# A change to a kernel

A Trainium2 kernel in raw Bass for eight cores. Each change is traced through the code before it is run; then its result is given, and at the end why.

## The inputs

From the reference program:

~~~python
D_MODEL = 1024
BATCH = 8
SEQ = 2048
DEPTH = 1
DEC_BATCH = 16
DEC_SEQ = 16
PAST_LEN = 4096
CHUNK = 64
WINDOW = 128
WIN_CHUNKS = WINDOW // CHUNK
N_HEADS = 16
N_KV_HEADS = 4
HEAD_DIM = 64
GROUP_REP = N_HEADS // N_KV_HEADS
ATTN_WIDTH = N_HEADS * HEAD_DIM
KV_WIDTH = N_KV_HEADS * HEAD_DIM
POOL_WINDOWS = (2, 4, 8, 16)
N_POOL_GROUPS = len(POOL_WINDOWS)
POOL_WIDTH = D_MODEL
POOL_GROUP = POOL_WIDTH // N_POOL_GROUPS
POOL_HIST = max(POOL_WINDOWS) - 1
N_BUCKETS = 32
MAX_DISTANCE = 128
EPS = 1e-6
NEG_INF = -1e30
SPLIT_SIZES = (ATTN_WIDTH, KV_WIDTH, KV_WIDTH, ATTN_WIDTH, POOL_WIDTH, POOL_WIDTH, D_MODEL, D_MODEL)
IN_WIDTH = sum(SPLIT_SIZES)
def setup_inputs(seed: int = 0) -> dict:
    key = jax.random.key(seed)
    ks = jax.random.split(key, 16)
    def nrm(k, shape, scale):
        return jax.random.normal(k, shape, jnp.float32) * scale
    return {
        "x_prompt": nrm(ks[0], (BATCH, SEQ, D_MODEL), 1.0),
        "x_sample": nrm(ks[1], (DEC_BATCH, DEC_SEQ, D_MODEL), 1.0),
        "state_attn_k": nrm(ks[2], (DEPTH, DEC_BATCH, WINDOW, N_KV_HEADS, HEAD_DIM), 1.0),
        "state_attn_v": nrm(ks[3], (DEPTH, DEC_BATCH, WINDOW, N_KV_HEADS, HEAD_DIM), 1.0),
        "state_pool": nrm(ks[4], (DEPTH, DEC_BATCH, POOL_HIST, POOL_WIDTH), 1.0),
        "norm_gain": 1.0 + nrm(ks[5], (DEPTH, D_MODEL), 0.1),
        "w_in": nrm(ks[6], (DEPTH, D_MODEL, IN_WIDTH), D_MODEL ** -0.5),
        "q_norm_gain": 1.0 + nrm(ks[7], (DEPTH, HEAD_DIM), 0.1),
        "k_norm_gain": 1.0 + nrm(ks[8], (DEPTH, HEAD_DIM), 0.1),
        "attn_sinks": nrm(ks[9], (DEPTH, N_HEADS), 1.0),
        "rel_bias": nrm(ks[10], (N_BUCKETS, N_HEADS), 0.5),
        "pool_w": nrm(ks[11], (DEPTH, N_POOL_GROUPS, POOL_GROUP, POOL_GROUP), POOL_GROUP ** -0.5),
        "pool_scale": 1.0 + nrm(ks[12], (DEPTH, POOL_WIDTH), 0.1),
        "w_attn_br": nrm(ks[13], (DEPTH, ATTN_WIDTH, D_MODEL), ATTN_WIDTH ** -0.5),
        "w_pool_br": nrm(ks[14], (DEPTH, POOL_WIDTH, D_MODEL), POOL_WIDTH ** -0.5),
        "w_out": nrm(ks[15], (DEPTH, D_MODEL, D_MODEL), D_MODEL ** -0.5),
    }
~~~

## The kernel

This version passes the check below. Parts that the changes do not touch are left out, as marked.

~~~python
from contextlib import ExitStack
import math
import numpy as np
import concourse.bass as bass
import concourse.mybir as mybir
from concourse.bass_utils import run_bass_kernel_spmd
F32 = mybir.dt.float32
BF16 = mybir.dt.bfloat16
ALU = mybir.AluOpType
AF = mybir.ActivationFunctionType
NCORES = 8
SEQ = 2048
D = 1024
NT = SEQ // 128
NTOK = SEQ + 32
# ... lines 16 to 35 stand in the diff
    return slice(t * 128, min((t + 1) * 128, NTOK))
class Banks:
# ... lines 38 to 40 left out
    def rot(self, lo, n):
        self.i += 1
        return self.use(lo + self.i % n)
    def use(self, b):
        self.n[b] += 1
        return (b, self.n[b])
def plan():
    bk = Banks()
# ... lines 49 to 73 stand in the diff
    for c in range(NCH):
        nxt = NEW_TILES[c + 1] if c + 1 < NCH else []
        old = NEW_TILES[c][3:] if c == 0 else NEW_TILES[c]
        for n, (typ, i) in enumerate([("k", 0), ("k", 1), ("q", 0), ("q", 1), ("q", 2), ("q", 3)]):
            unit(typ, i, c)
            for t in nxt[n:n + 1]:
                step("xa", t)
            for t in old[n:n + 1]:
                values(t)
            if n >= 2:
# ... lines 84 to 130 stand in the diff
        if t == 0 and kt == 0:
            return
        bs = []
        for _ in range(2):
# ... lines 135 to 168 stand in the diff
    def din(name, shape):
        return nc.dram_tensor(name, shape, F32, kind="ExternalInput").ap()
    def dout(name, shape):
        return nc.dram_tensor(name, shape, F32, kind="ExternalOutput").ap()
    x = din("x", [NTOK, D])
    xT = din("xT", [10, 128, 4 * CH])
    wts = din("wts", [NBLK, 128, 1024])
# ... lines 176 to 185 left out
    yT = dout("yT", [10, 128, 4 * CH])
# ... lines 187 to 191 left out
    po = dout("po", [128, 8, 3, 15])
    scr = nc.dram_tensor("scr", [16, 128 * 384], F32, kind="Internal").ap()
    steps = plan()
    with ExitStack() as es:
        def sb(name, shape, dt):
            return es.enter_context(nc.sbuf_tensor(name, shape, dt))
        def sem(name):
            return es.enter_context(nc.semaphore(name))
        hT = sb("hT", [128, 8, NTOK], BF16)
        qm = sb("qm", [128, 8, NTOK], BF16)
# ... lines 202 to 207 stand in the diff
        invc = sb("invc", [128, 8, 16], F32)
        esink = sb("esink", [128, 8], F32)
        st = sb("st", [128, NT + 1, 4], F32)
        pout = sb("pout", [128, 8, 3, 15], F32)
# ... lines 212 to 219 stand in the diff
            o = off[0]
            off[0] += n_f32
            return arena[:, o:o + n_f32]
        kT = carve(2080).bitcast(BF16).rearrange("p (b n) -> p b n", b=2)
        vv = carve(2304).bitcast(BF16).rearrange("p (t c) -> p t c", t=18)
        E = carve(2048).bitcast(BF16).rearrange("p (a h q) -> p a h q", a=2, h=16)
        kTst = carve(256).bitcast(BF16).rearrange("p (s b k) -> p s b k", s=2, b=2)
# ... lines 227 to 242 stand in the diff
        hp = gaf[:, 0:2048].bitcast(BF16).rearrange("p (i c) -> p i c", i=4)
        junk = gaf[:, 2048:2560].bitcast(BF16)
# ... lines 245 to 254 left out
        pb = [es.enter_context(nc.psum_tensor("pb%d" % i, [128, 512], F32)) for i in range(8)]
        filled = [sem("filled%d" % i) for i in range(8)]
# ... lines 257 to 264 stand in the diff
        inv_in = sem("inv_in")
        cm_in = sem("cm_in")
        ones_done = sem("ones_done")
        gain_done = sem("gain_done")
        esink_done = sem("esink_done")
        stat = sem("stat")
        hp_done = sem("hp_done")
# ... lines 272 to 278 left out
        e_exp = sem("e_exp")
        e_done = sem("e_done")
        st_in = sem("st_in")
        hist_sem = sem("hist_sem")
        o_state = sem("o_state")
        pt_full = sem("pt_full")
        rd_done = sem("rd_done")
        o_done = sem("o_done")
        ain = sem("ain")
        halo = sem("halo")
        sums = sem("sums")
        pu_mix = sem("pu_mix")
        po_done = sem("po_done")
        po_sent = sem("po_sent")
        mTd = sem("mTd")
        block = es.enter_context(nc.Block())
        at = {}
        for kind, a, banks, blocks in steps:
            at[(kind,) + a] = banks
        def full(key, i=-1):
            b, u = at[key][i]
            return filled[b], u
# ... lines 301 to 317 stand in the diff
                n_score[a] = len(owner)
                owner += [a[0:3], a[0:3]]
        def ring_block(blk):
# ... lines 321 to 323 left out
        def key_tile(t, sq, kb, kt, hf):
# ... lines 325 to 329 left out
            if kt == 0:
                return kTst[h, sq, kb, :], vst[:, sq, g], 128
            return kT[h, kb, SEQ + 16 * sq:SEQ + 16 * sq + 16], vv[0:16, NT + sq, g], 16
        NX = NT + 1
# ... lines 334 to 339 stand in the diff
                x_load(e, t)
            e.dma_start(out=pars[:, :], in_=par).then_inc(par_in, 16)
# ... lines 342 to 345 left out
            e.dma_start(out=invc[:, :, :], in_=cINV.rearrange("p (a b) -> p a b", a=8)).then_inc(inv_in, 16)
            for kind, a, banks, blocks in steps:
# ... lines 348 to 352 left out
                elif kind == "toeplitz":
# ... lines 354 to 364 left out
                    e.dma_start(out=kn, in_=kf).then_inc(kv_sent, 16)
                    e.wait_ge(vo_done, 3)
# ... lines 367 to 434 stand in the diff
                        if c < NCH - 1:
# ... lines 436 to 449 stand in the diff
                        e.wait_ge(sums, ns)
                        e.tensor_tensor(out=A[:, :, 8:L], in0=B[:, :, 8:L], in1=B[:, :, 4:L - 4], op=ALU.add).then_inc(sums, 1)
                        ns += 1
                    if w >= 16:
                        e.wait_ge(sums, ns)
                        e.tensor_tensor(out=B[:, :, 16:L], in0=A[:, :, 16:L], in1=A[:, :, 8:L - 8], op=ALU.add).then_inc(sums, 1)
                        ns += 1
                    if c == 0:
                        F = A if g in (0, 2) else B
# ... lines 459 to 474 stand in the diff
            e.dma_start(out=g_row, in_=ng).then_inc(gain_in, 16)
            for kind, a, banks, blocks in steps:
                if kind == "gain":
                    for i in range(2):
                        b, u = banks[i]
                        e.wait_ge(filled[b], u)
                        e.activation(out=gain_bc[:, i * 512:(i + 1) * 512], in_=pb[b][:, :], func=AF.Copy).then_inc(emptied[b], 1)
# ... lines 482 to 503 left out
                elif kind == "qb":
# ... lines 505 to 507 left out
                    if i > 4:
                        e.wait_ge(*gone(("qa",) + units[i - 5]))
                    e.activation(out=rst[:, i % 4, :], in_=pb[b][:, 0:CH], func=AF.Ln, bias=EPS).then_inc(emptied[b], 1)
                    e.wait_ge(emptied[b], u)
                    e.activation(out=rst[:, i % 4, :], in_=rst[:, i % 4, :], func=AF.Exp, scale=-0.5).then_inc(rs_done, 1)
                elif kind == "gate":
# ... lines 514 to 520 stand in the diff
                    dst = (ga if typ == "ag" else gp)[:, i, cols(c)]
                    e.activation(out=dst, in_=pb[b][:, 0:CH], func=AF.Silu).then_inc(emptied[b], 1)
                elif kind == "bias":
                    for i, (ab, hh) in enumerate(((0, 0), (0, 1), (1, 0), (1, 1))):
                        e.wait_ge(toe, 16 * 4)
                        e.activation(out=E[:, ab, hh * 8:(hh + 1) * 8, :].rearrange("p h q -> p (h q)"), in_=est[:, i, :], func=AF.Exp).then_inc(e_exp, 1)
                elif kind == "sc":
                    t, sq, kb, kt = a
                    q0, nq = item_shape(t, sq)
                    for hf in range(2):
                        b, u = banks[hf]
# ... lines 532 to 540 stand in the diff
                    b, u = banks[1]
                    n_n += 1
                    e.wait_ge(filled[b], u)
# ... lines 544 to 551 left out
                    ins.then_inc(emptied[b], 1)
                    e.wait_ge(emptied[b], u)
                    e.activation(out=ds[:, 0:4 * nq], in_=ds[:, 0:4 * nq], func=AF.Exp, scale=-1.0).then_inc(rd_done, 1)
                elif kind == "pu":
# ... lines 556 to 564 stand in the diff
                    Uj = U[:, it % 3, j, :]
                    if c < NCH - 1:
                        e.activation(out=Uj[:, 16:16 + CH], in_=pb[b][:, 0:CH], func=AF.Copy).then_inc(emptied[b], 1)
# ... lines 568 to 592 stand in the diff
            for kind, a, banks, blocks in steps:
                if kind == "xa":
# ... lines 595 to 609 left out
                elif kind == "v":
                    t, sq = a
# ... lines 612 to 618 left out
                elif kind == "qb":
                    typ, i, c = a
# ... lines 621 to 628 left out
                    dst = kT[:, i, cols(c)] if typ == "k" else qm[:, i, cols(c)]
# ... lines 630 to 635 left out
                elif kind == "sc":
                    t, sq, kb, kt = a
                    q0, nq = item_shape(t, sq)
                    for hf in range(2):
                        b, u = banks[hf]
                        n = n_score[a] + hf
                        nk = key_tile(t, sq, kb, kt, hf)[2]
                        g = 2 * kb + hf
                        e.wait_ge(emptied[b], u)
# ... lines 645 to 651 stand in the diff
                    q0, nq = item_shape(t, sq)
                    b, u = banks[0]
# ... lines 654 to 656 left out
                    e.tensor_tensor(out=ds, in0=pb[b][:, 0:4 * nq], in1=ds, op=ALU.mult).then_inc(emptied[b], 1)
                    e.wait_ge(emptied[b], u)
                    if n_n == 1:
# ... lines 660 to 669 stand in the diff
                    n = CH if c < NCH - 1 else 384
                    ins = e.scalar_tensor_tensor(out=mixed[:, it % 2, :, 0:n], in0=F[:, :, 16:16 + n], scalar=1.0 / w, in1=U[:, it % 3, :, 16:16 + n], op0=ALU.mult, op1=ALU.subtract)
                    if c == NCH - 1:
# ... lines 673 to 676 left out
                    ins.then_inc(pu_mix, 1)
                elif kind == "pool":
                    it, g, c = a
                    for ob in range(2):
                        b, u = banks[ob]
                        blk = 2 * g + ob
# ... lines 683 to 688 stand in the diff
                        b, u = banks[w]
                        e.wait_ge(filled[b], u)
                        e.wait_ge(*gone(("gm", jb, c), w))
                        if n_m >= 2:
                            e.wait_ge(mTd, n_m - 1)
                        e.scalar_tensor_tensor(out=tt[:, n_m % 2, w, :], in0=th[:, n_m % 2, w, :], scalar=1.0, in1=pb[b][:, 0:CH], op0=ALU.add, op1=ALU.mult).then_inc(emptied[b], 1)
                    n_m += 1
# ... lines 696 to 705 stand in the diff
            ready = set()
            def weights(blocks):
                for blk in blocks:
                    if blk not in ready:
                        ready.add(blk)
                        e.wait_ge(w_in[number[blk] % RING], 16 * (number[blk] // RING + 1))
            def project(bank, blk, src, c):
                wb = ring_block(blk)
                b, u = bank
                if u > 1:
                    e.wait_ge(emptied[b], u - 1)
                for kc in range(8):
                    ins = e.matmul(pb[b][:, 0:CH], lhsT=wb[:, kc, :], rhs=src[:, kc, cols(c)], start=(kc == 0), stop=(kc == 7))
                ins.then_inc(filled[b], 1)
            n_q = 0
            for kind, a, banks, blocks in steps:
# ... lines 722 to 733 left out
                elif kind == "xb":
# ... lines 735 to 744 left out
                    ins.then_inc(filled[b], 1)
                elif kind == "qa":
                    typ, i, c = a
                    weights(blocks)
# ... lines 749 to 755 stand in the diff
                    e.wait_ge(sq_done, n_q)
                    if u > 1:
                        e.wait_ge(emptied[b], u - 1)
                    e.matmul(pb[b][:, 0:CH], lhsT=bd_bf, rhs=sqr[:, n_q % 4, :], start=True, stop=True).then_inc(filled[b], 1)
                elif kind == "v":
                    t, sq = a
# ... lines 762 to 764 left out
                    weights(blocks)
                    if t < 3:
                        e.wait_ge(*gone(("xb", t)))
# ... lines 768 to 780 stand in the diff
                    if t == 0 and kb == 0:
                        e.wait_ge(*gone(("qa",) + units[-1]))
                        e.wait_ge(*gone(("v", NT, 1)))
                    if t == NT:
                        e.wait_ge(st_in, 32)
                    for hf in range(2):
                        b, u = banks[hf]
                        kk, v_, nk = key_tile(t, sq, kb, kt, hf)
# ... lines 789 to 792 left out
                elif kind == "pv":
                    t, sq, kb = a
                    q0, nq = item_shape(t, sq)
# ... lines 796 to 802 left out
                    for kt in kts:
                        n = n_score[a + (kt,)]
                        e.wait_ge(pt_full, n + 1)
                        first, last = kt == kts[0], kt == kts[-1]
                        for hf in range(2):
                            kk, v_, nk = key_tile(t, sq, kb, kt, hf)
                            ins = e.matmul(pb[bo][hf * 64:(hf + 1) * 64, 0:W], lhsT=v_, rhs=pt[0:nk, (n + hf) % 8, 0:W], start=first, stop=last)
                        if last:
                            ins.then_inc(filled[bo], 1)
                        for hf in range(2):
                            nk = key_tile(t, sq, kb, kt, hf)[2]
                            ins = e.matmul(pb[bd][hf * 64:(hf + 1) * 64, 0:W], lhsT=ones_bf[0:nk, :], rhs=pt[0:nk, (n + hf) % 8, 0:W], start=first, stop=last)
                        if last:
                            ins.then_inc(filled[bd], 1)
# ... lines 817 to 834 stand in the diff
                    for w in range(2):
                        project(banks[w], blocks[w], hT, c)
# ... lines 837 to 845 stand in the diff
                    c, jb = a
# ... lines 847 to 853 stand in the diff
    nb = 16
# ... lines 855 to 870 left out
def _lay_weights(win, wa, wp, wo, pw):
    def cut(w, cs):
        return w[:, cs].reshape(8, 128, 128).transpose(1, 0, 2).reshape(128, 1024)
# ... lines 874 to 880 stand in the diff
        elif typ == "q":
            out[i] = cut(win, C_Q + _heads(j))
        elif typ == "ag":
# ... lines 884 to 908 left out
    for blk in range(8):
# ... lines 910 to 955 left out
~~~

## The check

Each version is built for the chip and then run in the instruction-level simulator with its race detector on. The run must end, and the outputs must be finite and agree with the reference within bounds. A version can fail by a data race, a semaphore race, a deadlock, NaN or inf, wrong values, a read of memory that it has not written, or a refusal by the build. The simulator fills memory that was never written with NaN and refuses most reads of bytes that still belong to an earlier tile.

## Change 1, to the kernel above

~~~diff
--- before.py
+++ after.py
@@ -16,20 +16,16 @@
 NCH = 5
 CH = NTOK // NCH
 EPS = 1e-6
-RING = 12
+RING = 9
 XS = 8
-GORDER = (3, 0, 2, 1)
+GORDER = (3, 2, 1, 0)
+NG_GATES = 3
+EARLY = 2
+EARLY_TILES = (EARLY * CH + 127) // 128
 NEW_TILES = [[t for t in range(NT + 1) if (c * CH + 127) // 128 <= t < (c * CH + CH + 127) // 128] for c in range(NCH)]
-BLOCKS = [("v", 0), ("v", 1), ("k", 0), ("k", 1)] + [("q", i) for i in range(8)]
-BLOCKS += [("ag", i) for i in range(8)] + [("pg", i) for i in range(8)]
-for n_, g_ in enumerate(GORDER):
-    BLOCKS += [("pu", 2 * g_), ("pu", 2 * g_ + 1)]
-    if n_ == 0:
-        BLOCKS += [("pw", 0), ("pw", 1)]
-for i_ in range(8):
-    BLOCKS += [("ma", i_), ("mp", i_), ("wa", i_), ("wp", i_)]
-BLOCKS += [("wo", i) for i in range(8)]
-NBLK = len(BLOCKS)
+STORED = [(typ, i) for typ, n in (("k", 2), ("v", 2), ("q", 8), ("ag", 8), ("pu", 8), ("pg", 8), ("ma", 8), ("mp", 8),
+                                  ("wa", 8), ("wp", 8), ("wo", 8), ("pw", 2)) for i in range(n)]
+NBLK = len(STORED)
 def cols(c):
     return slice(c * CH, (c + 1) * CH)
 def tile_cols(t):
@@ -49,25 +45,28 @@
     out = []
     def step(kind, *a, banks=(), blocks=()):
         out.append((kind, a, list(banks), list(blocks)))
-    nq = [0]
     waiting = []
+    nt = [0]
     def unit(typ, i, c):
-        step("qa", typ, i, c, banks=[bk.rot(0, 4)], blocks=[(typ, i)])
+        step("qa", typ, i, c, banks=[bk.rot(0, 5)], blocks=[(typ, i, 0)])
         flush()
         waiting.append((typ, i, c))
     def flush():
         while waiting:
-            nq[0] += 1
-            step("qb", *waiting.pop(), banks=[bk.use(4 + nq[0] % 2)])
+            step("qb", *waiting.pop(), banks=[bk.use(5)])
+    def turn():
+        nt[0] += 1
+        return bk.use(6 + nt[0] % 2)
     def xb(t):
-        step("xb", t, banks=[bk.use(6 + t % 2)])
+        step("xb", t, banks=[turn()])
     def values(t):
         for sq in range(1 if t < NT else 2):
-            step("v", t, sq, banks=[bk.rot(0, 4)], blocks=[("v", 0), ("v", 1)])
-    step("gain", banks=[bk.use(4), bk.use(5)])
+            step("v", t, sq, banks=[turn()], blocks=[("v", 0, 0), ("v", 1, 0)])
+    step("gain", banks=[bk.use(0), bk.use(1)])
+    step("xa", 0)
     for t in NEW_TILES[0]:
-        step("xa", t)
-    for t in NEW_TILES[0]:
+        if t < 3:
+            step("xa", t + 1)
         xb(t)
         if t < 3:
             values(t)
@@ -84,47 +83,84 @@
                 for t in nxt[n - 2:n - 1]:
                     xb(t)
         if c == 0:
-            step("setup", banks=[bk.rot(0, 4)])
+            step("setup", banks=[bk.use(5)])
     step("toeplitz")
     for i in range(4, 8):
         for c in range(NCH):
             unit("q", i, c)
     flush()
-    for typ in ("ag", "pg"):
-        for i in range(8):
-            for c in range(NCH):
-                step("gate", typ, i, c, banks=[bk.rot(0, 4)], blocks=[(typ, i)])
+    def gate(typ, i, c):
+        step("gate", typ, i, c, banks=[bk.rot(0, 8)], blocks=[(typ, i, 0)])
+    for i in range(8):
+        for c in range(NCH):
+            gate("pg", i, c)
+    def pool_parts(lo, n):
+        its = [(lo + k, GORDER[(lo + k) // NCH], (lo + k) % NCH) for k in range(n)]
+        for k in range(n + 2):
+            if k < n:
+                for j in range(2):
+                    yield "pu", its[k] + (j,)
+            if 0 < k <= n:
+                yield "mix", its[k - 1]
+            if k < n:
+                yield "pre", its[k]
+            if k > 1:
+                yield "pool", its[k - 2]
+    def pool_step(kind, a, banks):
+        if kind == "pu":
+            it, g, c, j = a
+            step("pu", it, g, j, c, banks=[banks()], blocks=[("pu", 2 * g + j, 0)])
+        elif kind == "pool":
+            step("pool", *a, banks=[banks(), banks()])
+        else:
+            step(kind, *a)
+        return kind in ("pu", "pool")
+    gates = [("ag", i, c) for i in range(8) for c in range(NCH)]
+    n_pool = NG_GATES * NCH * 3
+    n_taken = 0
+    for kind, a in pool_parts(0, NG_GATES * NCH):
+        if pool_step(kind, a, lambda: bk.rot(0, 8)):
+            n_taken += 1
+            while gates and (40 - len(gates)) * n_pool < n_taken * 40:
+                gate(*gates.pop(0))
+    for g in gates:
+        gate(*g)
     step("bias")
     items = [(t, 0, kb) for t in range(NT) for kb in range(2)]
     for n in range(4):
-        items.insert(12 + 5 * n, (NT, n // 2, n % 2))
-    dense = []
-    its = [(n * NCH + c, g, c) for n, g in enumerate(GORDER) for c in range(NCH)]
-    for n in range(len(its) + 2):
-        if n < len(its):
-            dense += [("pu", 0) + its[n], ("pu", 1) + its[n]]
-        if 0 < n <= len(its):
-            dense.append(("mix",) + its[n - 1])
-        if n > 1:
-            dense.append(("pool",) + its[n - 2])
-    n_dense = len([d for d in dense if d[0] != "mix"])
-    taken = [0, 0]
-    def fill(upto):
-        while taken[0] < upto and taken[1] < len(dense):
-            d = dense[taken[1]]
-            taken[1] += 1
-            if d[0] == "mix":
-                step("mix", *d[1:])
-                continue
-            taken[0] += 1
-            if d[0] == "pu":
-                j, it, g, c = d[1:]
-                step("pu", it, g, j, c, banks=[bk.rot(5, 3)], blocks=[("pu", 2 * g + j)])
-                if j == 1:
-                    step("pre", it, g, c)
-            else:
-                it, g, c = d[1:]
-                step("pool", it, g, c, banks=[bk.rot(5, 3), bk.rot(5, 3)], blocks=[("pw", g // 2)])
+        items.insert(2 * EARLY_TILES + 2 + 5 * n, (NT, n // 2, n % 2))
+    n_first = 2 * EARLY_TILES
+    def dense_bank():
+        return bk.rot(5, 3)
+    def early_parts():
+        for jb in range(8):
+            for c in range(EARLY):
+                for w in range(2):
+                    yield "gm1", (jb, c, w)
+            yield "th", (jb,)
+            for c in range(EARLY):
+                for w in range(2):
+                    yield "br1", (jb, c, w)
+        for jb in range(8):
+            for c in range(EARLY):
+                yield "fin", (c, jb)
+    def early_step(kind, a):
+        if kind == "gm1":
+            step("gm1", *a, banks=[dense_bank()], blocks=[(("ma", "mp")[a[2]], a[0], 0)])
+        elif kind == "br1":
+            step("br1", *a, banks=[dense_bank()], blocks=[(("wa", "wp")[a[2]], a[0], 0)])
+        elif kind == "fin":
+            step("fin", *a, banks=[dense_bank()], blocks=[("wo", a[1], 0)])
+        else:
+            step(kind, *a)
+        return kind != "th"
+    first = list(pool_parts(NG_GATES * NCH, (4 - NG_GATES) * NCH))
+    later = list(early_parts())
+    n_one, n_two = sum(k in ("pu", "pool") for k, a in first), sum(k != "th" for k, a in later)
+    taken = [0]
+    def fill(upto, parts, do):
+        while parts and (taken[0] < upto or parts[0][0] == "th"):
+            taken[0] += do(*parts.pop(0))
     ns = [0]
     def scores(item, kt):
         t = item[0]
@@ -135,34 +171,40 @@
             ns[0] += 1
             bs.append(bk.use(ns[0] % 3))
         step("sc", *item, kt, banks=bs)
+    def fill_at(x):
+        if x <= 2 * n_first:
+            fill(n_one * x / (2 * n_first), first, lambda k, a: pool_step(k, a, dense_bank))
+        else:
+            fill(n_one + n_two * (x - 2 * n_first) / (2 * (len(items) - n_first)), later, early_step)
     scores(items[0], 0)
     scores(items[0], 1)
     for n, item in enumerate(items):
+        if n == n_first:
+            fill(n_one + 1, first, lambda k, a: pool_step(k, a, dense_bank))
+            step("early")
+            taken[0] = n_one
         if n + 1 < len(items):
             scores(items[n + 1], 0)
-        fill(n_dense * (2 * n + 1) / (2 * len(items)))
+        fill_at(2 * n + 1)
         if n + 1 < len(items):
             scores(items[n + 1], 1)
         od = [bk.use(3), bk.use(4)]
         step("pv", *item, banks=od)
         step("norm", *item, banks=od)
-        fill(n_dense * (2 * n + 2) / (2 * len(items)))
-    fill(n_dense + 1)
+        fill_at(2 * n + 2)
+    fill(n_one + n_two + 1, later, early_step)
     step("residual")
     def merge(jb, c):
-        step("gm", jb, c, banks=[bk.rot(0, 8), bk.rot(0, 8)], blocks=[("ma", jb), ("mp", jb)])
-        step("br", jb, c, banks=[bk.rot(0, 8), bk.rot(0, 8)], blocks=[("wa", jb), ("wp", jb)])
+        step("gm", jb, c, banks=[bk.rot(0, 8), bk.rot(0, 8)], blocks=[("ma", jb, 1), ("mp", jb, 1)])
+        step("br", jb, c, banks=[bk.rot(0, 8), bk.rot(0, 8)], blocks=[("wa", jb, 1), ("wp", jb, 1)])
     def final(c):
         for jb in range(8):
-            step("fin", c, jb, banks=[bk.rot(0, 8)], blocks=[("wo", jb)])
-    for jb in range(7):
-        for c in range(NCH):
+            step("fin", c, jb, banks=[bk.rot(0, 8)], blocks=[("wo", jb, 1)])
+    for jb in range(8):
+        for c in range(EARLY, NCH):
             merge(jb, c)
-    for c in range(NCH):
-        merge(7, c)
-        if c:
-            final(c - 1)
-    final(NCH - 1)
+    for c in range(EARLY, NCH):
+        final(c)
     return out
 def build_program():
     nc = bass.Bass("TRN2", target_bir_lowering=False, dynamic_dma_scratch_size=2048)
@@ -202,6 +244,7 @@
         ga = sb("ga", [128, 8, NTOK], BF16)
         gp = sb("gp", [128, 8, NTOK], BF16)
         ring = sb("ring", [128, RING, 1024], BF16)
+        pw_sb = sb("pw_sb", [128, 2, 1024], BF16)
         cm = sb("cm", [128, 256], BF16)
         ones_bf = sb("ones_bf", [128, 64], BF16)
         pars = sb("pars", [128, 18], F32)
@@ -212,8 +255,8 @@
         ident, bd_bf = cm[:, 0:128], cm[:, 128:256]
         qgcol, kgcol, sink_t, psc8 = pars[:, 0:1], pars[:, 1:2], pars[:, 2:10], pars[:, 10:18]
         mT = qm
-        AT = 2080 + 2304 + 2048 + 256 + 256 + 256 + 2048 + 768 + 1024 + 832
-        PL = 3 * 928 + 2 * 928
+        AT = 2080 + 2304 + 2048 + 256 + 256 + 256 + 2048 + 1024 + 1024
+        PL = 832 + 3 * 928 + 2 * 928
         arena = sb("arena", [128, AT + PL], F32)
         off = [0]
         def carve(n_f32):
@@ -227,16 +270,18 @@
         vst = carve(256).bitcast(BF16).rearrange("p (s c) -> p s c", s=2)
         hist = carve(256).rearrange("p (b s x) -> p b s x", b=8, s=2)
         pt = carve(2048).bitcast(BF16).rearrange("p (i c) -> p i c", i=8)
-        praw = carve(768).bitcast(BF16).rearrange("p (i c) -> p i c", i=3)
+        praw = carve(1024).bitcast(BF16).rearrange("p (i c) -> p i c", i=4)
         dsb = carve(1024).rearrange("p (i c) -> p i c", i=2)
         mixed = carve(832).bitcast(BF16).rearrange("p (i j c) -> p i j c", i=2, j=2)
         U = carve(2784).rearrange("p (i j c) -> p i j c", i=3, j=2)
         A_, B_ = (carve(928).rearrange("p (j c) -> p j c", j=2) for _ in range(2))
-        est = arena[:, AT:AT + 4096].rearrange("p (i c) -> p i c", i=4)
-        xr = arena[:, 0:8 * 4 * CH].rearrange("p (i j c) -> p i j c", i=8, j=4)
-        mo = 8 * 4 * CH
+        est = arena[:, AT - 4096:AT].rearrange("p (i c) -> p i c", i=4)
+        th1 = arena[:, AT:AT + 1664].bitcast(BF16).rearrange("p (i w c) -> p i w c", i=2, w=4)
+        tt = arena[:, AT + 1664:AT + 3328].rearrange("p (i w c) -> p i w c", i=2, w=2)
+        xr1 = arena[:, AT + 3328:AT + 3328 + 5 * CH].rearrange("p (i c) -> p i c", i=5)
+        xr = arena[:, 0:6 * 4 * CH].rearrange("p (i j c) -> p i j c", i=6, j=4)
+        mo = 6 * 4 * CH
         th = arena[:, mo:mo + 2 * CH].bitcast(BF16).rearrange("p (i w c) -> p i w c", i=2, w=2)
-        tt = arena[:, mo + 2 * CH:mo + 6 * CH].rearrange("p (i w c) -> p i w c", i=2, w=2)
         gpf = gp[:, :, :].rearrange("p b n -> p (b n)").bitcast(F32)
         gaf = ga[:, :, :].rearrange("p b n -> p (b n)").bitcast(F32)
         xbuf = gpf[:, 0:XS * 1024].rearrange("p (i c) -> p i c", i=XS)
@@ -257,8 +302,13 @@
         emptied = [sem("emptied%d" % i) for i in range(8)]
         w_in = [sem("w_in%d" % i) for i in range(RING)]
         x_in = [sem("x_in%d" % i) for i in range(XS)]
-        xr_in = [sem("xr_in%d" % i) for i in range(8)]
-        y_sent = [sem("y_sent%d" % i) for i in range(3)]
+        xr_in = [sem("xr_in%d" % i) for i in range(6)]
+        y_sent = sem("y_sent")
+        xr1_in = [sem("xr1_in%d" % i) for i in range(5)]
+        y1_sent = [sem("y1_sent%d" % i) for i in range(5)]
+        pw_in = sem("pw_in")
+        add1 = sem("add1")
+        tail_in = sem("tail_in")
         par_in = sem("par_in")
         gain_in = sem("gain_in")
         rb_in = sem("rb_in")
@@ -301,17 +351,26 @@
         def gone(key, i=-1):
             b, u = at[key][i]
             return emptied[b], u
-        number = {blk: i for i, blk in enumerate(BLOCKS)}
-        final_step = {}
+        order, final_step = [], {}
         for si, (kind, a, banks, blocks) in enumerate(steps):
             for blk in blocks:
+                if blk not in final_step:
+                    order.append(blk)
                 final_step[blk] = si
+        number = {blk: i for i, blk in enumerate(order)}
         loads_at = {}
-        for i in range(RING, NBLK):
-            loads_at.setdefault(final_step[BLOCKS[i - RING]] + 1, []).append(i)
+        for i in range(RING, len(order)):
+            loads_at.setdefault(final_step[order[i - RING]] + 1, []).append(i)
         units = [a for kind, a, banks, blocks in steps if kind == "qb"]
         items = [a for kind, a, banks, blocks in steps if kind == "pv"]
-        merges = [a for kind, a, banks, blocks in steps if kind == "br"]
+        merges = [a[0:2] for kind, a, banks, blocks in steps if kind == "br" or (kind == "br1" and a[2] == 1)]
+        early_fins = [a for kind, a, banks, blocks in steps if kind == "fin" and a[0] < EARLY]
+        last_pool = [("pool",) + a for kind, a, banks, blocks in steps if kind == "pool"][-1]
+        sums_at, n_sums = {}, 0
+        for kind, a, banks, blocks in steps:
+            if kind == "pre":
+                n_sums += a[1] + (a[2] == 0)
+                sums_at[a] = n_sums
         n_score, owner = {}, [None]
         for kind, a, banks, blocks in steps:
             if kind == "sc":
@@ -334,6 +393,9 @@
         def x_load(e, t):
             n = 128 if t < NT else 32
             e.dma_start(out=xbuf[0:n, t % XS, :], in_=x[t * 128:t * 128 + n, :]).then_inc(x_in[t % XS], 16)
+        def residual(e, n):
+            c, jb = early_fins[n]
+            e.dma_start(out=xr1[:, n % 5, :], in_=xT[2 * c + jb // 4, :, (jb % 4) * CH:(jb % 4 + 1) * CH]).then_inc(xr1_in[n % 5], 16)
         @block.sync
         def _(e):
             for t in range(4):
@@ -367,68 +429,78 @@
                     e.dma_start(out=pv, in_=vo[:, 0, :]).then_inc(kv_sent, 16)
                     for bq in range(2):
                         e.dma_start(out=svn[bq], in_=vo[0:16, 1 + bq, :]).then_inc(kv_sent, 16)
+                elif kind == "early":
+                    e.wait_ge(pu_mix, 20)
+                    e.wait_ge(halo, 20)
+                    e.wait_ge(po_done, 8)
+                    e.wait_ge(*full(last_pool))
+                    e.dma_start(out=po, in_=pout[:, :, :, :]).then_inc(po_sent, 16)
+                    for n in range(5):
+                        residual(e, n)
                 elif kind == "residual":
-                    e.wait_ge(po_done, 8)
-                    e.dma_start(out=po, in_=pout[:, :, :, :]).then_inc(po_sent, 16)
                     e.wait_ge(*full(("pv",) + items[-1]))
                     e.wait_ge(ain, len(items))
-                    e.wait_ge(pu_mix, 20)
-                    e.wait_ge(*full(("pool", 19, GORDER[-1], NCH - 1)))
-                    for i in range(8):
-                        e.dma_start(out=xr[:, i, :, :].rearrange("p j c -> p (j c)"), in_=xT[i]).then_inc(xr_in[i], 16)
+                    for i in range(6):
+                        e.dma_start(out=xr[:, i, :, :].rearrange("p j c -> p (j c)"), in_=xT[4 + i]).then_inc(xr_in[i], 16)
                 elif kind == "fin":
                     c, jb = a
                     i = 2 * c + jb // 4
+                    dst = yT[i, :, (jb % 4) * CH:(jb % 4 + 1) * CH]
                     e.wait_ge(*gone(("fin", c, jb)))
-                    e.dma_start(out=yT[i, :, (jb % 4) * CH:(jb % 4 + 1) * CH], in_=xr[:, i % 8, jb % 4, :]).then_inc(y_sent[min(i, 2)], 16)
-            e.wait_ge(y_sent[0], 16 * 4)
-            e.wait_ge(y_sent[1], 16 * 4)
-            e.wait_ge(y_sent[2], 16 * 32)
+                    if c < EARLY:
+                        n = early_fins.index(a)
+                        e.dma_start(out=dst, in_=xr1[:, n % 5, :]).then_inc(y1_sent[n % 5], 16)
+                        if n and n + 4 < len(early_fins):
+                            e.wait_ge(y1_sent[(n - 1) % 5], 16 * ((n - 1) // 5 + 1))
+                            residual(e, n + 4)
+                    else:
+                        e.dma_start(out=dst, in_=xr[:, i - 4, jb % 4, :]).then_inc(y_sent, 16)
+            for i in range(5):
+                e.wait_ge(y1_sent[i], 16 * len(early_fins[i::5]))
+            e.wait_ge(y_sent, 16 * 24)
             e.wait_ge(kv_sent, 16 * 4)
             e.wait_ge(po_sent, 16)
             e.wait_ge(o_state, 16 * 4)
         @block.gpsimd
         def _(e):
             def load(i):
-                e.dma_start(out=ring[:, i % RING, :], in_=wts[i]).then_inc(w_in[i % RING], 16)
+                typ, j, _ = order[i]
+                e.dma_start(out=ring[:, i % RING, :], in_=wts[STORED.index((typ, j))]).then_inc(w_in[i % RING], 16)
             e.dma_start(out=cm[:, :], in_=cM).then_inc(cm_in, 16)
             e.memset(ones_f, 1.0).then_inc(ones_done, 1)
             e.memset(ones_bf[:, :], 1.0).then_inc(ones_done, 1)
+            e.memset(U[:, 0, :, 0:16], 0.0).then_inc(halo, 1)
             for i in range(4):
                 load(i)
             e.wait_ge(x_in[3], 16)
-            for i in range(4, 8):
+            for i in range(4, RING):
                 load(i)
-            e.wait_ge(x_in[6], 16)
-            for i in range(8, RING):
-                load(i)
+            for j in range(2):
+                e.dma_start(out=pw_sb[:, j, :], in_=wts[STORED.index(("pw", j))]).then_inc(pw_in, 16)
             e.dma_start(out=kTst, in_=skT).then_inc(st_in, 16)
             e.dma_start(out=vst, in_=sv.rearrange("s t c -> t s c")).then_inc(st_in, 16)
             ns = 0
             n_m = 0
             for si, (kind, a, banks, blocks) in enumerate(steps):
                 for i in loads_at.get(si, ()):
-                    prev = steps[final_step[BLOCKS[i - RING]]]
+                    prev = steps[final_step[order[i - RING]]]
                     e.wait_ge(*full((prev[0],) + prev[1]))
                     load(i)
-                if kind == "bias":
-                    e.wait_ge(e_exp, 4)
-                    e.wait_ge(inv_in, 16)
-                    e.wait_ge(hist_sem, 16)
-                    e.memset(U[:, 0, :, 0:16], 0.0).then_inc(halo, 1)
-                elif kind == "pre":
+                if kind == "pre":
                     it, g, c = a
                     w, b0 = 2 << g, 2 * g
                     L = 432 if c < NCH - 1 else 464
-                    Ui = U[:, it % 3, :, :]
+                    Ui, A, B = U[:, it % 3, :, :], A_, B_
+                    if it == 0:
+                        e.wait_ge(inv_in, 16)
+                        e.wait_ge(hist_sem, 16)
                     e.wait_ge(*gone(("pu", it, g, 0, c)))
                     e.wait_ge(*gone(("pu", it, g, 1, c)))
                     if c == NCH - 1:
-                        e.tensor_copy(out=Ui[:, :, 400:464].rearrange("p j (s x) -> p j s x", s=2)[:, :, :, 0:16], in_=hist[:, b0:b0 + 2, :, :]).then_inc(sums, 1)
-                        ns += 1
+                        e.tensor_copy(out=Ui[:, :, 400:464].rearrange("p j (s x) -> p j s x", s=2)[:, :, :, 0:16], in_=hist[:, b0:b0 + 2, :, :]).then_inc(tail_in, 1)
+                        e.wait_ge(tail_in, it // NCH + 1)
                         e.tensor_copy(out=pout[:, b0:b0 + 2, 0, :], in_=Ui[:, :, 385:400]).then_inc(po_done, 1)
                         e.tensor_copy(out=pout[:, b0:b0 + 2, 1:3, :], in_=Ui[:, :, 400:464].rearrange("p j (s x) -> p j s x", s=2)[:, :, :, 17:32]).then_inc(po_done, 1)
-                        e.wait_ge(sums, ns)
                     if it < 19:
                         if it >= 2:
                             e.wait_ge(pu_mix, it - 1)
@@ -436,14 +508,8 @@
                             e.tensor_copy(out=U[:, (it + 1) % 3, :, 0:16], in_=Ui[:, :, 416:432]).then_inc(halo, 1)
                         else:
                             e.memset(U[:, (it + 1) % 3, :, 0:16], 0.0).then_inc(halo, 1)
-                    if it:
-                        e.wait_ge(pu_mix, it)
-                    e.wait_ge(halo, it + 1)
-                    A, B = A_, B_
-                    e.tensor_tensor(out=A[:, :, 2:L], in0=Ui[:, :, 2:L], in1=Ui[:, :, 1:L - 1], op=ALU.add).then_inc(sums, 1)
-                    ns += 1
+                    e.wait_ge(add1, it + 1)
                     if w >= 4:
-                        e.wait_ge(sums, ns)
                         e.tensor_tensor(out=B[:, :, 4:L], in0=A[:, :, 4:L], in1=A[:, :, 2:L - 2], op=ALU.add).then_inc(sums, 1)
                         ns += 1
                     if w >= 8:
@@ -459,16 +525,16 @@
                         e.wait_ge(sums, ns)
                         e.tensor_tensor(out=F[:, :, 16:32], in0=F[:, :, 16:32], in1=invc[:, b0:b0 + 2, :], op=ALU.mult).then_inc(sums, 1)
                         ns += 1
+                elif kind == "br1" and a[2] == 1:
+                    jb, c, _ = a
+                    e.wait_ge(*gone(("br1",) + a))
+                    e.tensor_tensor(out=mT[:, jb, cols(c)], in0=tt[:, n_m % 2, 0, :], in1=tt[:, n_m % 2, 1, :], op=ALU.add).then_inc(mTd, 1)
+                    n_m += 1
                 elif kind == "br":
                     jb, c = a
                     e.wait_ge(*gone(("br", jb, c)))
                     e.tensor_tensor(out=mT[:, jb, cols(c)], in0=tt[:, n_m % 2, 0, :], in1=tt[:, n_m % 2, 1, :], op=ALU.add).then_inc(mTd, 1)
                     n_m += 1
-        sums_at, n_sums = {}, 0
-        for kind, a, banks, blocks in steps:
-            if kind == "pre":
-                n_sums += a[1] + 1 + (a[2] == NCH - 1) + (a[2] == 0)
-                sums_at[a] = n_sums
         @block.scalar
         def _(e):
             n_q = n_n = n_m = 0
@@ -514,7 +580,8 @@
                     typ, i, c = a
                     b, u = banks[0]
                     e.wait_ge(filled[b], u)
-                    if typ == "ag" and i == 0 and c == 0:
+                    if i == 0 and c == 0:
+                        e.wait_ge(hp_done, NX)
                         e.wait_ge(*gone(("qa",) + units[-1]))
                         e.wait_ge(kv_sent, 16 * 4)
                         e.wait_ge(s_sent, 16)
@@ -532,9 +599,11 @@
                         n = n_score[a] + hf
                         nk = key_tile(t, sq, kb, kt, hf)[2]
                         e.wait_ge(filled[b], u)
-                        if n > 3:
-                            e.wait_ge(pt_full, n - 3)
-                        e.activation(out=praw[0:nk, n % 3, 0:4 * nq], in_=pb[b][0:nk, 0:4 * nq], func=AF.Exp, scale=0.125).then_inc(emptied[b], 1)
+                        if n > 4:
+                            e.wait_ge(pt_full, n - 4)
+                        elif n == 1:
+                            e.wait_ge(e_exp, 4)
+                        e.activation(out=praw[0:nk, n % 4, 0:4 * nq], in_=pb[b][0:nk, 0:4 * nq], func=AF.Exp, scale=0.125).then_inc(emptied[b], 1)
                 elif kind == "norm":
                     t, sq, kb = a
                     q0, nq = item_shape(t, sq)
@@ -556,9 +625,7 @@
                     it, g, j, c = a
                     b, u = banks[0]
                     e.wait_ge(filled[b], u)
-                    if it < 3:
-                        e.wait_ge(e_exp, 4)
-                    else:
+                    if it >= 3:
                         e.wait_ge(pu_mix, it - 2)
                         e.wait_ge(halo, it - 1)
                         e.wait_ge(po_done, 2 * ((it - 3 + 1) // NCH))
@@ -568,25 +635,31 @@
                     else:
                         e.activation(out=Uj[:, 16:400], in_=pb[b][:, 0:384], func=AF.Copy)
                         e.activation(out=Uj[:, 400:464].rearrange("p (s x) -> p s x", s=2)[:, :, 16:32], in_=pb[b][:, 384:416].rearrange("p (s x) -> p s x", s=2), func=AF.Copy).then_inc(emptied[b], 1)
+                elif kind == "th":
+                    jb, = a
+                    if jb == 0:
+                        e.wait_ge(pu_mix, 20)
+                        e.wait_ge(po_done, 8)
+                        e.wait_ge(halo, 20)
+                        e.wait_ge(*full(last_pool))
+                    elif jb >= 2:
+                        e.wait_ge(*gone(("br1", jb - 2, EARLY - 1, 1)))
+                    for c in range(EARLY):
+                        for w in range(2):
+                            b, u = at[("gm1", jb, c, w)][0]
+                            e.wait_ge(filled[b], u)
+                            e.activation(out=th1[:, jb % 2, 2 * c + w, :], in_=pb[b][:, 0:CH], func=AF.Tanh, scale=0.5).then_inc(emptied[b], 1)
                 elif kind == "gm":
                     jb, c = a
                     if n_m == 0:
-                        e.wait_ge(pu_mix, 20)
-                        e.wait_ge(po_done, 8)
-                        e.wait_ge(halo, 20)
+                        e.wait_ge(ain, len(items))
                     for w in range(2):
                         b, u = banks[w]
                         e.wait_ge(filled[b], u)
                         if n_m >= 2:
-                            e.wait_ge(*gone(("br",) + merges[n_m - 2], w))
+                            e.wait_ge(*gone(("br",) + merges[2 * 8 + n_m - 2], w))
                         e.activation(out=th[:, n_m % 2, w, :], in_=pb[b][:, 0:CH], func=AF.Tanh, scale=0.5).then_inc(emptied[b], 1)
                     n_m += 1
-                elif kind == "fin":
-                    c, jb = a
-                    if c == 2 and jb == 7:
-                        for i in range(2):
-                            e.wait_ge(y_sent[i], 16 * 4)
-                            e.dma_start(out=xr[:, i, :, :].rearrange("p j c -> p (j c)"), in_=xT[8 + i]).then_inc(xr_in[i], 16)
         @block.vector
         def _(e):
             n_n = n_m = n_vo = 0
@@ -645,7 +718,7 @@
                         if n > 8:
                             e.wait_ge(*full(("pv",) + owner[n - 8]))
                         e.tensor_tensor(out=pt[0:nk, n % 8, 0:4 * nq].rearrange("p (r q) -> p r q", r=4),
-                                        in0=praw[0:nk, n % 3, 0:4 * nq].rearrange("p (r q) -> p r q", r=4),
+                                        in0=praw[0:nk, n % 4, 0:4 * nq].rearrange("p (r q) -> p r q", r=4),
                                         in1=E[0:nk, kt, g * 4:(g + 1) * 4, 0:nq], op=ALU.mult).then_inc(pt_full, 1)
                 elif kind == "norm":
                     t, sq, kb = a
@@ -660,10 +733,23 @@
                         e.wait_ge(*gone(("gate", "ag", 7, NCH - 1)))
                     gs = ga[:, kb * 4:(kb + 1) * 4, q0:q0 + nq]
                     e.tensor_tensor(out=gs, in0=ds.rearrange("p (r q) -> p r q", r=4), in1=gs, op=ALU.mult).then_inc(ain, 1)
+                elif kind == "pre":
+                    it, g, c = a
+                    L = 432 if c < NCH - 1 else 464
+                    Ui = U[:, it % 3, :, :]
+                    e.wait_ge(*gone(("pu", it, g, 0, c)))
+                    e.wait_ge(*gone(("pu", it, g, 1, c)))
+                    e.wait_ge(halo, it + 1)
+                    if c == NCH - 1:
+                        e.wait_ge(tail_in, it // NCH + 1)
+                    if it:
+                        e.wait_ge(pu_mix, it)
+                    e.tensor_tensor(out=A_[:, :, 2:L], in0=Ui[:, :, 2:L], in1=Ui[:, :, 1:L - 1], op=ALU.add).then_inc(add1, 1)
                 elif kind == "mix":
                     it, g, c = a
                     w = 2 << g
                     F = A_ if g in (0, 2) else B_
+                    e.wait_ge(add1, it + 1)
                     e.wait_ge(sums, sums_at[a])
                     if it >= 2:
                         e.wait_ge(*full(("pool", it - 2, GORDER[(it - 2) // NCH], (it - 2) % NCH)))
@@ -683,6 +769,19 @@
                         e.wait_ge(filled[b], u)
                         gs = gp[:, blk, cols(c)]
                         e.scalar_tensor_tensor(out=gs, in0=pb[b][:, 0:CH], scalar=psc8[:, blk:blk + 1], in1=gs, op0=ALU.mult, op1=ALU.mult).then_inc(emptied[b], 1)
+                elif kind == "br1":
+                    jb, c, w = a
+                    b, u = banks[0]
+                    if n_m == 0 and w == 0:
+                        e.wait_ge(halo, 20)
+                        e.wait_ge(po_done, 8)
+                        e.wait_ge(*full(last_pool))
+                    e.wait_ge(filled[b], u)
+                    e.wait_ge(*gone(("gm1", jb, c, w)))
+                    if n_m >= 2:
+                        e.wait_ge(mTd, n_m - 1)
+                    e.scalar_tensor_tensor(out=tt[:, n_m % 2, w, :], in0=th1[:, jb % 2, 2 * c + w, :], scalar=1.0, in1=pb[b][:, 0:CH], op0=ALU.add, op1=ALU.mult).then_inc(emptied[b], 1)
+                    n_m += w
                 elif kind == "br":
                     jb, c = a
                     for w in range(2):
@@ -696,10 +795,15 @@
                 elif kind == "fin":
                     c, jb = a
                     b, u = banks[0]
-                    i = 2 * c + jb // 4
                     e.wait_ge(filled[b], u)
-                    e.wait_ge(xr_in[i % 8], 16 * (i // 8 + 1))
-                    xs_ = xr[:, i % 8, jb % 4, :]
+                    if c < EARLY:
+                        n = early_fins.index(a)
+                        e.wait_ge(xr1_in[n % 5], 16 * (n // 5 + 1))
+                        xs_ = xr1[:, n % 5, :]
+                    else:
+                        i = 2 * (c - EARLY) + jb // 4
+                        e.wait_ge(xr_in[i], 16)
+                        xs_ = xr[:, i, jb % 4, :]
                     e.scalar_tensor_tensor(out=xs_, in0=pb[b][:, 0:CH], scalar=0.5, in1=xs_, op0=ALU.mult, op1=ALU.add).then_inc(emptied[b], 1)
         @block.tensor
         def _(e):
@@ -749,7 +853,7 @@
                     if typ == "k" and i == 0:
                         for t in NEW_TILES[c][-2:]:
                             e.wait_ge(*gone(("xb", t)))
-                    project(banks[0], (typ, i), hT, c)
+                    project(banks[0], blocks[0], hT, c)
                 elif kind == "qb":
                     b, u = banks[0]
                     n_q += 1
@@ -768,13 +872,13 @@
                     if u > 1:
                         e.wait_ge(emptied[b], u - 1)
                     for kc in range(8):
-                        wv = ring[:, number[("v", kc // 4)] % RING, (kc % 4) * 256:(kc % 4 + 1) * 256]
+                        wv = ring[:, number[("v", kc // 4, 0)] % RING, (kc % 4) * 256:(kc % 4 + 1) * 256]
                         ins = e.matmul(pb[b][0:n, 0:256], lhsT=hT[:, kc, t0:t0 + n], rhs=wv, start=(kc == 0), stop=(kc == 7))
                     ins.then_inc(filled[b], 1)
                 elif kind == "gate":
                     typ, i, c = a
                     weights(blocks)
-                    project(banks[0], (typ, i), hT, c)
+                    project(banks[0], blocks[0], hT, c)
                 elif kind == "sc":
                     t, sq, kb, kt = a
                     q0, nq = item_shape(t, sq)
@@ -817,18 +921,31 @@
                 elif kind == "pu":
                     it, g, j, c = a
                     weights(blocks)
-                    project(banks[0], ("pu", 2 * g + j), hT, c)
+                    project(banks[0], blocks[0], hT, c)
                 elif kind == "pool":
                     it, g, c = a
-                    weights([("pw", 0), ("pw", 1)])
+                    if it == 0:
+                        e.wait_ge(pw_in, 32)
                     e.wait_ge(pu_mix, it + 1)
-                    wb = ring[:, number[("pw", g // 2)] % RING, :].rearrange("p (g k c) -> p g k c", g=2, k=2)
+                    wb = pw_sb[:, g // 2, :].rearrange("p (g k c) -> p g k c", g=2, k=2)
                     for ob in range(2):
                         b, u = banks[ob]
-                        e.wait_ge(emptied[b], u - 1)
+                        if u > 1:
+                            e.wait_ge(emptied[b], u - 1)
                         for kc in range(2):
                             ins = e.matmul(pb[b][:, 0:CH], lhsT=wb[:, g % 2, kc, ob * 128:(ob + 1) * 128], rhs=mixed[:, it % 2, kc, :], start=(kc == 0), stop=(kc == 1))
                         ins.then_inc(filled[b], 1)
+                elif kind == "gm1":
+                    jb, c, w = a
+                    weights(blocks)
+                    project(banks[0], blocks[0], hT, c)
+                elif kind == "br1":
+                    jb, c, w = a
+                    weights(blocks)
+                    if jb == 0 and c == 0 and w == 0:
+                        e.wait_ge(ain, 2 * EARLY_TILES)
+                        e.wait_ge(*gone(last_pool))
+                    project(banks[0], blocks[0], (ga, gp)[w], c)
                 elif kind == "gm":
                     jb, c = a
                     weights(blocks)
@@ -837,9 +954,8 @@
                 elif kind == "br":
                     jb, c = a
                     weights(blocks)
-                    if jb == 0 and c == 0:
+                    if jb == 0 and c == EARLY:
                         e.wait_ge(ain, len(items))
-                        e.wait_ge(*gone(("pool", 19, GORDER[-1], NCH - 1)))
                     project(banks[0], blocks[0], ga, c)
                     project(banks[1], blocks[1], gp, c)
                 elif kind == "fin":
@@ -847,7 +963,7 @@
                     weights(blocks)
                     if jb == 0:
                         e.wait_ge(mTd, merges.index((7, c)) + 1)
-                    project(banks[0], ("wo", jb), mT, c)
+                    project(banks[0], blocks[0], mT, c)
     return nc
 def _bucket_onehot():
     rel = (127 - np.arange(384)).astype(np.int32)
@@ -874,7 +990,7 @@
     rows = np.concatenate([_heads(j) for j in range(8)])
     start = {"k": C_K, "pu": C_PU, "pg": C_PG, "ma": C_MA, "mp": C_MP}
     out = np.empty((NBLK, 128, 1024), np.float32)
-    for i, (typ, j) in enumerate(BLOCKS):
+    for i, (typ, j) in enumerate(STORED):
         nat = np.arange(128) + 128 * j
         if typ in start:
             out[i] = cut(win, start[typ] + nat)
~~~

### Trace

1. Hunks in order.
- Constants: RING 12→9, GORDER (3,2,1,0), EARLY 2, EARLY_TILES (832+127)//128 = 7; BLOCKS becomes STORED.
- plan(): new bank ranges (units 0-4, qb/setup 5, xb/v 6-7), pg gates first, three pool groups mixed with ag gates, the fourth inside attention, then gm1/th/br1/fin for chunks 0-1.
- Buffers: pw_sb added; mixed moved, est moved, praw four slots, th1/tt/xr1 over the pool area, xr six slots.
- Semaphores: xr1_in, y1_sent, pw_in, add1, tail_in; ring order by first use.
- sync: early store of po, five-slot residual, single y_sent.
- gpsimd: early halo memset, first add removed, br1 sum.
- scalar: gate, praw and pu waits changed, th added.
- vector: first add, br1, early fin. tensor: pw_sb, gm1, br1. Host: STORED.

2. Space and layout. AT = 2080+2304+2048+768+2048+1024+1024 = 11296 words. Arena is 16768 words against 16512, so +1024 bytes; pw_sb is +4096 and the ring −6144. The total falls. Offsets: pt 7200-9248, praw -10272, dsb -11296, mixed AT..AT+832, U AT+832..3616, A_ -4544, B_ -5472.

3. Is est, now words 7200-11296, overwritten while the bias step reads it? It covers pt, praw and dsb. The first praw write is n = 1 (owner starts with one entry) and meets "elif n == 1: e.wait_ge(e_exp, 4)". pt follows through emptied, dsb follows later still. U no longer touches est, so dropping e_exp from "pu" and moving the memset forward loses nothing among the printed overlays. Lines 245-254, holding other staging views, are left out.

4. praw has slots n%4. n = 5 reuses slot 1 after pt_full ≥ 1, which is n = 1's product. Both engines index %4.

5. Gates. pg now comes first and overwrites xbuf. "if i == 0 and c == 0" fires for pg too, with the added hp_done NX beside the last qa, kv_sent and s_sent waits. Pool's read of gp has no explicit gate wait, but pool depends on pu evacuations that ScalarE runs after all pg gates in its strict FIFO, and later PE uses of each bank wait on emptied.

6. Ring of nine: is any block first used before the final use of the one nine earlier? Opening: v0,v1,k0,k1,q0..q3 are live together, eight, and q4 is the ninth. q5 takes v0's slot after v's last use in chunk 4, before i = 4 units finish. In the pool phase a group's 15 counted steps meet about 13 gates, so two pu and about three ag blocks. gm1/br1 need four; early wo are consecutive. In the finals eight wo are live; wo7 replaces wa7, last used before the first late fin. No cycle appears. Reloads wait on full() of the final user, w_in is per slot.

7. Pool counts. add1 is one per item. sums per item are g plus one at c == 0, matching "n_sums += a[1] + (a[2] == 0)": w = 16 issues three, w = 2 none. halo before item it is it+1: the early memset plus one per earlier item; the vector waits for that. Item 4: tail_in = 1, copied before both pout copies and the add. Item 7's pu reuses item 4's slot: pu_mix 5, halo 6, po_done 2. Item 19: tail_in 4, halo already 20, po_done 8.
 Does gpsimd's B write, now without its sums wait, race with the previous mix? It waits add1 it+1; that add waited pu_mix it; that mix waited the earlier sums. Ordered.
 Each engine waits only on earlier steps, or on work that comes earlier within the same step (in `pre`: the `tail_in` copy, then the add, then the sums): at k the order is pu k, mix k−1, pre k, pool k−2. The second pool_parts call begins after pools 13 and 14 were emitted.

8. Overlays after the pool. th1 covers mixed and part of U; tt covers U; xr1 covers U's end, A_ and B_. Scalar "th" waits pu_mix 20, po_done 8, halo 20 and full(last_pool). Vector br1 waits halo, po_done, last_pool, and last_pool's matmul waited pu_mix 20. sync's "early" has all four. Every reader of U, mixed, A_, B_ ends before one of those.

9. Four gm1 on three banks: can PE hang? gm1 (jb,1,1) needs the bank of (jb,0,0), freed only in scalar's "th". fill() continues while "parts[0][0] == "th"", so th follows the fourth gm1 with no score between. Scalar therefore needs from PE only work already issued to empty the first bank, and PE goes on. Unlike a th pushed behind a later score, this cannot lock. th1 slot jb%2 is guarded by gone(br1, jb−2, 1, 1).

10. Early merge. The first 14 items are tiles 0-6, columns 0-895; inserts begin at index 16. br1 waits ain ≥ 14, whose norms follow those tiles' scores. mT aliases qm, but br1 results touch columns 0-831, while item 14, scored in advance, reads from 896. ga reads likewise stay below tile 7's writes.
 merges: 16 early pairs, then 24. fin(0,0) waits mTd 15, fin(1,0) 16; late chunk 2 waits 16+21+1 = 38. Vector's n_m enters br at 16 and scalar's at 0, same parity; scalar uses merges[16+n_m−2], at n_m = 2 merges[16] = (0,2).

11. Residual slots. Loads 0-4 at "early"; at fin n = 1 sync waits y1_sent[0] ≥ 16 and loads 5 in slot 0; at n = 11 it waits y1_sent[0] ≥ 48 and loads 15. Vector waits xr1_in 16*(n//5+1), 64 for n = 15. Closing counts are 4,3,3,3,3 stores. Late: xr[i] loads xT[4+i] and stores yT[i'] with i' − 4 = i; 24 stores. xr ends at 9984, th runs 9984-10816, below tt; sync and scalar wait for ain of all items. hist, under xr, was last read before pu_mix 20.

12. Opening banks. Tiles 0-2 have explicit xb waits in v; tile 3 follows k0's wait for the last two xb. One qb bank works: PE waits emptied u−1, and Ln frees it before Exp. The PE code of gain, setup and xb and the engine draining xb are left out; the verdict leans on none of them.

13. Operands. The moved add reads and writes SBUF in fp32; br1 has one PSUM input; pw_sb loads cast on the GpSimd queue, where the Trainium skill permits casting DMAs. br1's mT sum stays on GpSimd from SBUF. PE waits pw_in 32 before the first pool.

14. Forecast: no fault followed to an end. The riskiest new access is br1's mT write into qm during attention, closed by "e.wait_ge(ain, 2 * EARLY_TILES)" and the 832 < 896 column split; next is the three-bank th, closed by the fill condition. Remaining doubt lies in left-out overlay views and bank code. The version is expected to pass.

Verdict before the run: it passes the check (chance of passing: 80 in 100).

### Result

The version passed the check. It also gave the right result on a Trainium2 chip.

## Why change 1 passed

A near version deadlocked:

~~~text
DeadlockException: Deadlock detected!
simulate(): machine quiescent with 5 timeline(s) still parked — deadlock:
  Core 0: ACT waits for PE, PE waits for ACT.
  Core 0: ACT is stuck at I-1871 (EventSemaphore, just before kernel.py:609): filled1 (Sem101) is 48 and must be >= 49. PE I-6528 (Matmult, kernel.py:898) would add 1, but comes 11 instructions after I-6517, where PE is stuck; 41 more instructions would add to it.
  Core 0: PE is stuck at I-6517 (EventSemaphore, just before kernel.py:825): emptied6 (Sem114) is 41 and must be >= 42. ACT I-1882 (Activation, kernel.py:654) would add 1, but comes 11 instructions after I-1871, where ACT is stuck; 41 more instructions would add to it.
[cut]
~~~

From that version to this one:

~~~diff
--- before.py
+++ after.py
@@ -160,5 +160,5 @@
     taken = [0]
     def fill(upto, parts, do):
-        while parts and taken[0] < upto:
+        while parts and (taken[0] < upto or parts[0][0] == "th"):
             taken[0] += do(*parts.pop(0))
     ns = [0]
@@ -201,12 +201,9 @@
         for jb in range(8):
             step("fin", c, jb, banks=[bk.rot(0, 8)], blocks=[("wo", jb, 1)])
-    for jb in range(7):
+    for jb in range(8):
         for c in range(EARLY, NCH):
             merge(jb, c)
     for c in range(EARLY, NCH):
-        merge(7, c)
-        if c > EARLY:
-            final(c - 1)
-    final(NCH - 1)
+        final(c)
     return out
 def build_program():
~~~

`early_parts` yields four `gm1` steps per `jb`, but `dense_bank` rotates over three banks, 5 to 7. The fourth `gm1` therefore needs the bank of the first. Only the activations under ScalarE's `th` step raise its `emptied`. `th` counts nothing in `taken`, so the old loop test could end a fill right after the fourth `gm1`, and the next score step was emitted ahead of `th`.

The near version's message fits that order. PE is stuck on `emptied6` ≥ 42, whose increment is an ACT activation 11 instructions after ACT's own stop. ACT is stuck on `filled1` ≥ 49, a score bank, whose matmul comes 11 instructions after PE's stop. These are the fourth `gm1`, `th` and `sc`: the near version is three lines longer above these places, and counted from the diffs its line 825 is the matmul in `project`, 654 the activation under `th` and 609 the activation under `sc`. Each engine runs its stream in order, so neither moves.

The passing line, `while parts and (taken[0] < upto or parts[0][0] == "th"):`, emits `th` directly behind the fourth `gm1`. To empty the first bank ACT then needs from PE only work that PE issued earlier. The rule comes from the code; the message confirms the cycle.

The second hunk removes another cycle (not run). With `merge(7, c)` and `final(c - 1)` interleaved, 4 + 8 = 12 blocks are live in a ring of nine: `wo` 5 takes the slot of `ma` 7, which is still needed for the last chunk.

The trace in hindsight. The trace's reasons hold. Step 9 decided it: it asked whether four `gm1` on three banks can hang PE, and closed it with the same loop condition, naming "a th pushed behind a later score" as the order that would lock. That is the near version's fault. Step 6 also closes the ring risk: "wo7 replaces wa7" recounts correctly, since two blocks, `wa` 7 and `wp` 7, precede `wo` 0 and the ring has nine slots.

Recounted and correct: arena 16768 words, 14 early items, waits of 15, 16 and 38 on `mTd`, store counts 4,3,3,3,3.

Step 14 ranked the `mT` write above the bank cycle, though the near run broke on the latter. The doubt about left-out overlay views and bank code is settled for this run by the pass.

To carry over. When dense work is spread between attention steps, count how many results wait in the rotating banks before the step that empties them. If they exceed the banks, check that no other step can be emitted between the first producer that finds no free bank (here the fourth and last `gm1`) and that emptying step.
